# A change to a kernel

A Trainium2 kernel in Tile for eight cores. Each change is traced through the code before it is run; then its result is given, and at the end why.

## The inputs

From the reference program:

~~~python
D_MODEL = 1024
BATCH = 1
SEQ = 1024
DEPTH = 1
D_MIX = D_MODEL
D_SSM = D_MIX // 2
D_ATTN = D_MIX // 2
SSM_GROUP_CH = 16
SSM_GROUPS = D_SSM // SSM_GROUP_CH
SSM_STATE = 64
HEAD_DIM = 64
N_HEADS = D_ATTN // HEAD_DIM
KV_HEADS = 2
Q_PER_KV = N_HEADS // KV_HEADS
WINDOW = 128
BLOCK = 128
D_PLE = 256
EPS = 1e-6
SPLIT_SIZES = (D_SSM, D_SSM, N_HEADS * HEAD_DIM, KV_HEADS * HEAD_DIM, KV_HEADS * HEAD_DIM, D_ATTN)
SPLIT_IDX = tuple(int(s) for s in np.cumsum(SPLIT_SIZES)[:-1])
D_IN = sum(SPLIT_SIZES)
kernel_name = "hymba_s5_swa_sink_alibi_layer"
_first_inputs = setup_float32
_narrow_inputs = setup_float32
~~~

The reference program's inputs, by name, type and shape, before any split over the cores:

~~~text
x: bfloat16 [1, 1024, 1024]
p: bfloat16 [1, 1, 1024, 256]
pre_norm_g: bfloat16 [1, 1024]
w_in: bfloat16 [1, 1024, 2304]
ssm_lam_re: bfloat16 [1, 32, 64]
ssm_lam_im: bfloat16 [1, 32, 64]
ssm_log_step: bfloat16 [1, 32]
ssm_b_re: bfloat16 [1, 32, 64, 16]
ssm_b_im: bfloat16 [1, 32, 64, 16]
ssm_c_re: bfloat16 [1, 32, 16, 64]
ssm_c_im: bfloat16 [1, 32, 16, 64]
ssm_d: bfloat16 [1, 512]
ssm_w_glu: bfloat16 [1, 512, 512]
ssm_b_glu: bfloat16 [1, 512]
attn_sinks: bfloat16 [1, 8]
w_out: bfloat16 [1, 1024, 1024]
post_norm_g: bfloat16 [1, 1024]
pl_w_proj: bfloat16 [1, 256, 1024]
pl_w_gate: bfloat16 [1, 1024, 1024]
pl_b_gate: bfloat16 [1, 1024]
~~~

## The kernel

This version passes the check below. Parts that the changes do not touch are left out, as marked.

~~~python
# ... lines 1 to 3 stand in the diff
import concourse.tile as tile
from concourse.replica_groups import (
    CoreAddress,
    get_dma_mask_from_physical,
    logical_to_physical_core_id,
)
ACT = mybir.ActivationFunctionType
ALU = mybir.AluOpType
AX = mybir.AxisListType
BF = mybir.dt.bfloat16
F32 = mybir.dt.float32
# ... lines 15 to 20 stand in the diff
    return {
        "x": (None, C8, None),
        "ssm_lam_re": (None, C8, None),
        "ssm_lam_im": (None, C8, None),
        "ssm_log_step": (None, C8),
        "ssm_b_re": (None, C8, None, None),
        "ssm_b_im": (None, C8, None, None),
        "ssm_c_re": (None, C8, None, None),
        "ssm_c_im": (None, C8, None, None),
        "ssm_d": (None, C8),
        "attn_sinks": (None, C8),
    }
def _consts():
    bf = ml_dtypes.bfloat16
    cb = np.zeros((128, 392), np.float32)
    cb[:, 0:128] = np.eye(128)
    lp = np.arange(128)
    cb[:, 128:256] = (lp[None, :] // 16) >= (lp[:, None] // 16)
    ch = np.arange(64)
    cb[0:64, 256:384] = (lp[None, :] % 16) == (ch[:, None] % 16)
    cb[0:64, 384:388] = (ch[:, None] // 16) == np.arange(4)[None, :]
    cf = np.zeros((128, 288), np.float32)
    cf[:, 0:128] = np.arange(128)[None, :]
    cf[:, 128:152] = np.array(list(range(7, -1, -1)) + list(range(-7, 1)) + list(range(1, 9)))[None, :]
    im = (np.arange(128) >= 64).astype(np.float32)
    cf[:, 152] = 0.25 + 0.25 * im
    cf[:, 153] = 0.5 + 0.25 * im
    cf[:, 154] = 0.5 * (1 - im)
    cf[:, 155] = 1 - 2 * im
    cf[:, 156] = -0.5
    cf[:, 157] = np.e
    cf[:, 160:288] = (np.arange(128) > 0)[None, :]
    q = np.arange(128)[:, None]
    s = np.arange(256)[None, :]
    dist = q + 128 - s
    ok = (dist >= 0) & (dist < 128)
    hb = np.stack([np.where(ok, -(2.0 ** -(h + 1)) * dist, -1e30) for h in range(8)])
    return cb.astype(bf), cf, hb.astype(np.float32).astype(bf)
def kernel(tc, ins, outs):
    nc = tc.nc
    cb_np, cf_np, hb_np = _consts()
# ... lines 62 to 194 stand in the diff
                V.tensor_sub(dst, src, r[:])
            f1 = T([128, 4], F32, "f1")
            frac(f1[:], wt[:], "f1r")
            f8a = T([128, 4], F32, "f8a")
            V.tensor_scalar(f8a[:], f1[:], 8.0, None, ALU.mult)
            f8 = T([128, 4], F32, "f8")
# ... lines 201 to 241 stand in the diff
            V.tensor_mul(T1[:], mag[:], sn[:, 96:192].rearrange("p (g k) -> p g k", g=4))
            def t4(name):
                return T([128, 4], F32, name)
            em, u1 = t4("em"), t4("u1")
            V.tensor_scalar(u1[:], th[:], -1.0, 1.0, ALU.mult, ALU.add)
            V.reciprocal(u1[:], u1[:])
            V.scalar_tensor_tensor(em[:], th[:], 2.0, u1[:], ALU.mult, ALU.mult)
            cm = t4("cm")
            V.tensor_mul(cm[:], shn[:], shn[:])
            V.tensor_scalar(cm[:], cm[:], -2.0, None, ALU.mult)
            nr, ni = t4("nr"), t4("ni")
            V.scalar_tensor_tensor(nr[:], cm[:], 1.0, em[:], ALU.add, ALU.mult)
            V.tensor_add(nr[:], nr[:], cm[:])
            V.scalar_tensor_tensor(ni[:], em[:], 1.0, s1n[:], ALU.add, ALU.mult)
# ... lines 256 to 263 left out
            V.tensor_add(qr[:], qr[:], q2[:])
            V.tensor_mul(qr[:], qr[:], den[:])
            V.tensor_mul(qi[:], ni[:], lamr)
            V.tensor_mul(q2[:], nr[:], lami)
            V.tensor_sub(qi[:], qi[:], q2[:])
            V.tensor_mul(qi[:], qi[:], den[:])
            qrb = qr[:].unsqueeze(2).to_broadcast([128, 4, 16])
            qib = qi[:].unsqueeze(2).to_broadcast([128, 4, 16])
            bbr, bbi, bt = (T([128, 4, 16], F32, n) for n in ("bbr", "bbi", "bt"))
            V.tensor_mul(bbr[:], bre[:], qrb)
            V.tensor_mul(bt[:], bim[:], qib)
            V.tensor_sub(bbr[:], bbr[:], bt[:])
# ... lines 276 to 309 stand in the diff
            nc.tensor.matmul(pD[:], lhsT=Rm, rhs=dG[:], start=True, stop=True)
            dv = t4("dv")
            V.tensor_copy(dv[:], pD[:])
            pM = PM("pM", F32, (128, 4, 128))
# ... lines 314 to 399 stand in the diff
            V.tensor_copy(vn[:], pv[:])
            skf = T([128, 1], F32, "skf")
            V.tensor_copy(skf[:], sk[:])
            mx = T([128, 8], F32, "mx")
            sm = T([128, 8], F32, "sm")
            ri = T([128, 8], F32, "ri")
            es = T([128, 8], F32, "es")
            Pe = T([128, 8, 256], BF, "Pe")
            Pn = T([128, 8, 256], BF, "Pn")
            PTs = T([128, 8, 256], BF, "PTs")
            nc.vector.memset(Pe[:, 0, 0:128], 0.0)
            pO = None
            for hh in range(2):
                pS = PB(f"pS{hh}")
                pSv = pS[:].rearrange("p (b s) -> p b s", b=4)
                for b in range(4):
                    i = hh * 4 + b
                    lo = 128 if i == 0 else 0
                    ks = 0 if i == 0 else (i - 1) * 128
                    nc.tensor.matmul(pSv[:, b, lo:256], lhsT=ident, rhs=hb[:, lo:256], start=True, stop=False)
                    nc.tensor.matmul(pSv[:, b, lo:256], lhsT=qT[:, i * 128:i * 128 + 128], rhs=kT[:, ks:i * 128 + 128], start=False, stop=True)
                sl = slice(hh * 4, hh * 4 + 4)
                if hh == 0:
                    V.reduce_max(mx[:, 0:1], pSv[:, 0, 128:256], axis=AX.X)
                    V.reduce_max(mx[:, 1:4], pSv[:, 1:4, :], axis=AX.X)
                else:
                    V.reduce_max(mx[:, sl], pSv, axis=AX.X)
                V.tensor_scalar(mx[:, sl], mx[:, sl], skf[:], -1.0, ALU.max, ALU.mult)
                for b in range(4):
                    i = hh * 4 + b
                    lo = 128 if i == 0 else 0
                    nc.scalar.activation(Pe[:, i, lo:256], pSv[:, b, lo:256], ACT.Exp, bias=mx[:, i:i + 1], accum_out=sm[:, i:i + 1])
                nc.scalar.activation(es[:, sl], mx[:, sl], ACT.Exp, bias=skf[:])
                V.tensor_add(ri[:, sl], sm[:, sl], es[:, sl])
                V.reciprocal(ri[:, sl], ri[:, sl])
                for b in range(4):
# ... lines 436 to 442 stand in the diff
                            nc.tensor.transpose(pt[:, b, s * 128:s * 128 + 128], Pn[:, i, s * 128:s * 128 + 128], ident)
                    i0 = hh * 4 + b2 * 2
                    nc.scalar.copy(PTs[:, i0:i0 + 2, :], pt[:])
            pO = PB("pO")
            for i in range(8):
                if i > 0:
                    nc.tensor.matmul(pO[64:128, i * 128:i * 128 + 128], lhsT=vn[:, i - 1, :], rhs=PTs[:, i, 0:128], start=True, stop=False)
                nc.tensor.matmul(pO[64:128, i * 128:i * 128 + 128], lhsT=vn[:, i, :], rhs=PTs[:, i, 128:256], start=(i == 0), stop=True)
            at = T([128, 8, 128], BF, "at")
            V.tensor_tensor(at[64:128], pO[64:128, :].rearrange(lj, l=8), za[64:128], ALU.mult)
# ... lines 453 to 459 stand in the diff
            V.tensor_copy(pTt[:], pp_[:])
            pR = PB("pR")
            for k in range(2):
# ... lines 463 to 469 stand in the diff
                    nc.tensor.matmul(pG[:, go, :], lhsT=wgp[:, gi, go],
                                     rhs=gT[:, gi * 128:gi * 128 + 128], start=(gi == 0), stop=(gi == 3))
# ... lines 472 to 530 stand in the diff
~~~

## The check

Each version is built for the chip and then run in the instruction-level simulator with its race detector on. The run must end, and the outputs must be finite and agree with the reference within bounds. A version can fail by a data race, a semaphore race, a deadlock, NaN or inf, wrong values, a read of memory that it has not written, or a refusal by the build. The simulator fills memory that was never written with NaN and refuses most reads of bytes that still belong to an earlier tile. Tile gives a tile its slot at its first write; tiles of one tag take their slots in the order in which the code first writes them, while other ready work may be reordered; a deadlock over slots is found when the kernel is built.

## Change 1, to the kernel above

~~~diff
--- before.py
+++ after.py
@@ -1,3 +1,4 @@
+from contextlib import ExitStack
 import numpy as np
 import ml_dtypes
 from concourse import mybir, bass
@@ -15,6 +16,7 @@
 GROUP = [list(range(8))]
 C8 = ("core_a", "core_b", "hbm")
 EPS = 1e-6
+DEPTH = 4
 MAGIC = 12582912.0
 TWO_PI = 6.2831850
 def input_shard_spec():
@@ -62,133 +64,154 @@
     cb_d = nc.inline_tensor(cb_np, name="cst_bf")
     cf_d = nc.inline_tensor(cf_np, name="cst_f32")
     hb_d = nc.inline_tensor(hb_np, name="head_bias")
-    with tc.sbuf_pool(name="sb", bufs=1) as sb, tc.psum_pool(name="ps", bufs=1) as psp:
+    with tc.sbuf_pool(name="sb", bufs=1) as sb, tc.psum_pool(name="ps", bufs=1) as psp, ExitStack() as stack:
         def T(shape, dt, name):
             return sb.tile(shape, dt, name=name)
         def PB(name, dt=F32, shape=(128, 1024)):
             return psp.tile(list(shape), dt, name=name, tag="big", bufs=3)
         def PM(name, dt=F32, shape=(128, 512)):
             return psp.tile(list(shape), dt, name=name, tag="med", bufs=2)
-        pid = nc.sync.partition_id()
-        xs = T([128, 1024], BF, "xs")
-        nc.sync.dma_start(out=xs[:], in_=ins["x"][0])
-        cb = T([128, 392], BF, "cb")
-        nc.scalar.dma_start(out=cb[:], in_=cb_d[:, :])
-        ident, tri, Rm, Gm = cb[:, 0:128], cb[:, 128:256], cb[0:64, 256:384], cb[0:64, 384:388]
-        s1 = T([28, 128], BF, "s1")
-        nc.scalar.dma_start(out=s1[0:8, :], in_=ins["pre_norm_g"][0].rearrange("(k p) -> k p", p=128))
-        for h in range(2):
-            nc.gpsimd.dma_start(out=s1[8:12, h * 64:h * 64 + 64], in_=ins["ssm_lam_re"][0])
-            nc.gpsimd.dma_start(out=s1[12:16, h * 64:h * 64 + 64], in_=ins["ssm_lam_im"][0])
-        nc.gpsimd.dma_start(out=s1[16:20, :].rearrange("g (r p) -> g r p", r=8),
-                            in_=ins["ssm_b_glu"][0].rearrange("(r g p) -> g r p", r=8, g=4))
-        nc.gpsimd.dma_start(out=s1[20:28, :], in_=ins["post_norm_g"][0].rearrange("(k p) -> k p", p=128))
-        cf = T([128, 288], F32, "cf")
-        nc.scalar.dma_start(out=cf[:], in_=cf_d[:, :])
-        jtab, ktab, jmask = cf[:, 0:128], cf[:, 128:152], cf[:, 160:288]
-        offA, offB, offS, sgn, mhalf, eul = (cf[:, i:i + 1] for i in (152, 153, 154, 155, 156, 157))
+        V, A, P, S = nc.vector, nc.scalar, nc.gpsimd, nc.sync
+        pool_order = tc.manual_schedule(engines={mybir.EngineType.Pool})
+        stack.enter_context(pool_order)
+        fl = "p g j -> p (g j)"
+        lj = "p (j l) -> p l j"
+        pid = S.partition_id()
+        warm = T([128, 1], F32, "warm")
+        V.memset(warm[:], 0.0)
+        A.activation(warm[:], warm[:], ACT.Sin)
+        ls = T([128, 4], BF, "ls")
+        s1 = T([20, 128], BF, "s1")
         cst = T([128, 2, 64], BF, "cst")
-        ls = T([128, 4], BF, "ls")
         sk = T([128, 1], BF, "sk")
         dd = T([64, 1], BF, "dd")
         bre = T([128, 4, 16], BF, "bre")
         bim = T([128, 4, 16], BF, "bim")
-        nc.scalar.dma_start(out=ls[:], in_=ins["ssm_log_step"][0].partition_broadcast(128))
-        for h in range(2):
-            nc.scalar.dma_start(out=cst[0:64, h, :], in_=ins["ssm_c_re"][0].rearrange("g p n -> (g p) n"))
-            nc.scalar.dma_start(out=cst[64:128, h, :], in_=ins["ssm_c_im"][0].rearrange("g p n -> (g p) n"))
-            nc.gpsimd.dma_start(out=bre[h * 64:h * 64 + 64], in_=ins["ssm_b_re"][0].rearrange("g n p -> n g p"))
-            nc.gpsimd.dma_start(out=bim[h * 64:h * 64 + 64], in_=ins["ssm_b_im"][0].rearrange("g n p -> n g p"))
-        nc.gpsimd.dma_start(out=sk[:], in_=ins["attn_sinks"][0].partition_broadcast(128))
-        nc.gpsimd.dma_start(out=dd[:], in_=ins["ssm_d"][0].unsqueeze(1))
+        P.dma_start(out=ls[:], in_=ins["ssm_log_step"][0].partition_broadcast(128))
+        dup = lambda ap: ap.unsqueeze(1).to_broadcast([ap.shape[0], 2, ap.shape[1]])
+        P.dma_start(out=s1[8:12, :].rearrange("g (h n) -> g h n", h=2), in_=dup(ins["ssm_lam_re"][0]))
+        P.dma_start(out=s1[12:16, :].rearrange("g (h n) -> g h n", h=2), in_=dup(ins["ssm_lam_im"][0]))
+        xs = T([128, 1024], BF, "xs")
+        S.dma_start(out=xs[:], in_=ins["x"][0])
+        cb = T([128, 392], BF, "cb")
+        S.dma_start(out=cb[:], in_=cb_d[:, :])
+        ident, tri, Rm, Gm = cb[:, 0:128], cb[:, 128:256], cb[0:64, 256:384], cb[0:64, 384:388]
+        S.dma_start(out=s1[0:8, :], in_=ins["pre_norm_g"][0].rearrange("(k p) -> k p", p=128))
+        cf = T([128, 288], F32, "cf")
+        S.dma_start(out=cf[:], in_=cf_d[:, :])
+        jtab, ktab, jmask = cf[:, 0:128], cf[:, 128:152], cf[:, 160:288]
+        offA, offB, offS, sgn, mhalf, eul = (cf[:, i:i + 1] for i in (152, 153, 154, 155, 156, 157))
+        S.dma_start(out=s1[16:20, :].rearrange("g (r p) -> g r p", r=8),
+                    in_=ins["ssm_b_glu"][0].rearrange("(r g p) -> g r p", r=8, g=4))
         wv = ins["w_in"][0].rearrange("(k p) n -> p k n", p=128)
         w1 = T([128, 8, 128], BF, "w1")
         w2 = T([128, 8, 128], BF, "w2")
         w3 = T([128, 8, 128], BF, "w3")
-        nc.sync.dma_start(out=w1[:, :, 0:64], in_=wv[:, :, bass.ds(pid * 64, 64)])
-        nc.sync.dma_start(out=w1[:, :, 64:128], in_=wv[:, :, bass.ds(pid * 64 + 512, 64)])
-        nc.sync.dma_start(out=w2[:, :, 0:64], in_=wv[:, :, bass.ds(pid * 64 + 1024, 64)])
-        nc.sync.dma_start(out=w2[:, :, 64:128], in_=wv[:, :, bass.ds(pid * 64 + 1792, 64)])
+        S.dma_start(out=w1[:, :, 0:64], in_=wv[:, :, bass.ds(pid * 64, 64)])
+        S.dma_start(out=w1[:, :, 64:128], in_=wv[:, :, bass.ds(pid * 64 + 512, 64)])
+        S.dma_start(out=w2[:, :, 0:64], in_=wv[:, :, bass.ds(pid * 64 + 1024, 64)])
+        S.dma_start(out=w2[:, :, 64:128], in_=wv[:, :, bass.ds(pid * 64 + 1792, 64)])
         kvo = (pid >> 2) * 64
-        nc.sync.dma_start(out=w3[:, :, 0:64], in_=wv[:, :, bass.ds(kvo + 1536, 64)])
-        nc.sync.dma_start(out=w3[:, :, 64:128], in_=wv[:, :, bass.ds(kvo + 1664, 64)])
+        S.dma_start(out=w3[:, :, 0:64], in_=wv[:, :, bass.ds(kvo + 1536, 64)])
+        S.dma_start(out=w3[:, :, 64:128], in_=wv[:, :, bass.ds(kvo + 1664, 64)])
         hb = T([128, 256], BF, "hb")
-        nc.sync.dma_start(out=hb[:], in_=hb_d[bass.ds(pid, 1), :, :].rearrange("o q s -> q (o s)"))
         xT = T([128, 4, 8, 2, 128], BF, "xT")
         xr = T([128, 1024], BF, "xr")
         szT = T([128, 4, 128], BF, "szT")
         gT = T([128, 512], BF, "gT")
         atT = T([128, 4, 128], BF, "atT")
-        fin = T([128, 8, 1024], BF, "fin")
-        nc.gpsimd.memset(fin[:], 0.0)
+        NP = 4
+        PW = 1024 // NP
+        fin = [T([128, 7, PW], BF, f"fin{c}") for c in range(NP)]
+        for c in range(NP):
+            V.memset(fin[c][:], 0.0)
+        lsf = T([128, 4], F32, "lsf")
+        V.tensor_copy(lsf[:], ls[:])
+        step = T([128, 4], F32, "step")
+        P.tensor_tensor(step[:], eul.to_broadcast([128, 4]), lsf[:], ALU.pow)
         sq = T([128, 1024], BF, "sq")
         ss = T([128, 1], F32, "ss")
-        nc.scalar.activation(sq[:], xs[:], ACT.Square, accum_out=ss[:])
         ms = T([128, 1], F32, "ms")
-        nc.vector.tensor_scalar(ms[:], ss[:], 1.0 / 1024, EPS, ALU.mult, ALU.add)
         rstd = T([128, 1], F32, "rstd")
-        nc.gpsimd.tensor_tensor(rstd[:], ms[:], mhalf, ALU.pow)
         xn = T([128, 1024], BF, "xn")
-        nc.vector.tensor_scalar(xn[:], xs[:], rstd[:], None, ALU.mult)
-        p1 = PM("p1", BF, (128, 28))
-        nc.tensor.transpose(p1[:], s1[:], ident[0:28, 0:28])
-        pT = T([128, 28], F32, "pT")
-        nc.vector.tensor_copy(pT[:], p1[:])
-        px = PM("px", BF, (128, 8, 128))
-        for k in range(8):
-            nc.tensor.transpose(px[:, k, :], xn[:, k * 128:k * 128 + 128], ident)
+        pT = T([128, 20], F32, "pT")
         xnT = T([128, 8, 128], BF, "xnT")
-        for h in range(2):
-            nc.vector.tensor_tensor(xnT[:, h * 4:h * 4 + 4, :], px[:, h * 4:h * 4 + 4, :],
-                                    pT[:, h * 4:h * 4 + 4].unsqueeze(2).to_broadcast([128, 4, 128]), ALU.mult)
+        with tc.high_priority():
+            A.activation(sq[:], xs[:], ACT.Square, accum_out=ss[:])
+            V.tensor_scalar(ms[:], ss[:], 1.0 / 1024, EPS, ALU.mult, ALU.add)
+            P.tensor_tensor(rstd[:], ms[:], mhalf, ALU.pow)
+            p1 = PM("p1", BF, (128, 20))
+            nc.tensor.transpose(p1[:], s1[:], ident[0:20, 0:20])
+            V.tensor_copy(pT[:], p1[:])
+            V.tensor_scalar(xn[:], xs[:], rstd[:], None, ALU.mult)
+            px = PM("px", BF, (128, 8, 128))
+            for k in range(8):
+                nc.tensor.transpose(px[:, k, :], xn[:, k * 128:k * 128 + 128], ident)
+            for h in range(4):
+                if h % 2 == 0:
+                    V.tensor_tensor(xnT[:, h * 2:h * 2 + 2, :], px[:, h * 2:h * 2 + 2, :],
+                                    pT[:, h * 2:h * 2 + 2].unsqueeze(2).to_broadcast([128, 2, 128]), ALU.mult)
+                else:
+                    for k in (2 * h, 2 * h + 1):
+                        A.activation(xnT[:, k, :], px[:, k, :], ACT.Copy, scale=pT[:, k:k + 1])
         with tc.collective(replica_groups=GROUP,
-                           shared_outs=[t[:] for t in (xT, xr, szT, gT, atT, fin)], sems=9) as cc:
-            for i in range(4):
-                n = cc.remote_dma_broadcast_einops(
-                    xT[:, i].rearrange("p s k t -> p s (k t)"), xnT[:, 2 * i:2 * i + 2, :].rearrange("p k t -> p (k t)"),
-                    remote_sem=cc.sems[i], repeat="R p f -> S p R f")
-                cc.wait_inc(cc.sems[i], n, acquire=[xT[:, i]])
-            last_x = cc.last_trigger
-            n = cc.remote_dma_broadcast_einops(xr[:], xs[:], remote_sem=cc.sems[4], rearrange="R (j S) f -> S (R j) f")
-            cc.wait_inc(cc.sems[4], n, acquire=[xr[:]])
+                           shared_outs=[t[:] for t in (xT, xr, szT, gT, atT, *fin)], sems=8 + NP) as cc:
+            with tc.high_priority():
+                for i in range(4):
+                    n = cc.remote_dma_broadcast_einops(
+                        xT[:, i].rearrange("p s k t -> p s (k t)"), xnT[:, 2 * i:2 * i + 2, :].rearrange("p k t -> p (k t)"),
+                        remote_sem=cc.sems[i], repeat="R p f -> S p R f")
+                    cc.wait_inc(cc.sems[i], n, acquire=[xT[:, i]])
+                last_x = cc.last_trigger
+                n = cc.remote_dma_broadcast_einops(xr[:], xs[:], remote_sem=cc.sems[4], rearrange="R (j S) f -> S (R j) f")
+                cc.wait_inc(cc.sems[4], n, acquire=[xr[:]])
+            P.dma_start(out=cst[0:64], in_=dup(ins["ssm_c_re"][0].rearrange("g p n -> (g p) n")))
+            P.dma_start(out=cst[64:128], in_=dup(ins["ssm_c_im"][0].rearrange("g p n -> (g p) n")))
+            for h in range(2):
+                P.dma_start(out=bre[h * 64:h * 64 + 64], in_=ins["ssm_b_re"][0].rearrange("g n p -> n g p"))
+                P.dma_start(out=bim[h * 64:h * 64 + 64], in_=ins["ssm_b_im"][0].rearrange("g n p -> n g p"))
+            P.dma_start(out=sk[:], in_=ins["attn_sinks"][0].partition_broadcast(128))
+            P.dma_start(out=dd[:], in_=ins["ssm_d"][0].unsqueeze(1))
+            loads = []
             def after_x(i):
                 tc.add_manual_dep(i.ins, last_x.ins.name, mybir.DependencyInfo(
                     mybir.DependencyClass.Sync, mybir.DependencyReason.DATA), reason="after the x exchange")
+                if len(loads) >= DEPTH:
+                    tc.add_manual_dep(i.ins, loads[-DEPTH].ins.name, mybir.DependencyInfo(
+                        mybir.DependencyClass.Sync, mybir.DependencyReason.DATA), reason="few loads ahead of the exchanges")
+                loads.append(i)
             wg = T([128, 4, 512], BF, "wg")
             wgv = ins["ssm_w_glu"][0].rearrange("(r g p) n -> g r p n", r=8, g=4)
             wo = T([128, 8, 1024], BF, "wo")
             wov = ins["w_out"][0].rearrange("(h r g p) n -> h g r p n", h=2, r=8, g=4)
+            after_x(S.dma_start(out=hb[:], in_=hb_d[bass.ds(pid, 1), :, :].rearrange("o q s -> q (o s)")))
             for g in range(4):
-                after_x(nc.sync.dma_start(out=wg[:, g, :], in_=wgv[g].rearrange("r p n -> r p n")))
+                after_x(S.dma_start(out=wg[:, g, :], in_=wgv[g].rearrange("r p n -> r p n")))
+            prw = T([128, 256], BF, "prw")
+            after_x(S.dma_start(out=prw[:], in_=ins["p"][0, 0].rearrange("(j l) d -> l j d", l=8)[bass.ds(pid, 1)].rearrange("l j d -> j (l d)")))
+            wp = T([128, 2, 1024], BF, "wp")
+            after_x(S.dma_start(out=wp[:], in_=ins["pl_w_proj"][0].rearrange("(k p) n -> p k n", p=128)))
+            bgt = T([1, 1024], BF, "bgt")
+            after_x(S.dma_start(out=bgt[:], in_=ins["pl_b_gate"][:, :]))
+            pgb = T([128, 1024], BF, "pgb")
+            after_x(S.dma_start(out=pgb[:], in_=ins["post_norm_g"][0].partition_broadcast(128)))
             for h in (1, 0):
                 for g in range(4):
-                    after_x(nc.sync.dma_start(out=wo[:, h * 4 + g, :], in_=wov[h, g]))
-            prw = T([128, 256], BF, "prw")
-            after_x(nc.sync.dma_start(out=prw[:], in_=ins["p"][0, 0].rearrange("(j l) d -> l j d", l=8)[bass.ds(pid, 1)].rearrange("l j d -> j (l d)")))
-            wp = T([128, 2, 1024], BF, "wp")
-            after_x(nc.sync.dma_start(out=wp[:], in_=ins["pl_w_proj"][0].rearrange("(k p) n -> p k n", p=128)))
-            bgt = T([1, 1024], BF, "bgt")
-            after_x(nc.sync.dma_start(out=bgt[:], in_=ins["pl_b_gate"][:, :]))
-            pgb = T([128, 1024], BF, "pgb")
-            after_x(nc.sync.dma_start(out=pgb[:], in_=ins["post_norm_g"][0].partition_broadcast(128)))
+                    after_x(S.dma_start(out=wo[:, h * 4 + g, :], in_=wov[h, g]))
             wgt = T([128, 8, 1024], BF, "wgt")
             for k in range(8):
-                after_x(nc.sync.dma_start(out=wgt[:, k, :], in_=ins["pl_w_gate"][0, k * 128:k * 128 + 128, :]))
-            wgp = T([128, 4, 4, 128], BF, "wgp")
-            for gi in range(4):
-                nc.gpsimd.tensor_copy(wgp[:, gi].rearrange("k g (r p) -> k g r p", r=8),
-                                      wg[:, gi, :].rearrange("k (r g p) -> k g r p", r=8, g=4))
-            V = nc.vector
-            step = T([128, 4], F32, "step")
-            lsf = T([128, 4], F32, "lsf")
-            V.tensor_copy(lsf[:], ls[:])
-            nc.gpsimd.tensor_tensor(step[:], eul.to_broadcast([128, 4]), lsf[:], ALU.pow)
+                after_x(S.dma_start(out=wgt[:, k, :], in_=ins["pl_w_gate"][0, k * 128:k * 128 + 128, :]))
             lamr, lami = pT[:, 8:12], pT[:, 12:16]
             av = T([128, 4], F32, "av")
             V.tensor_mul(av[:], lamr, step[:])
             wt = T([128, 4], F32, "wt")
             V.tensor_mul(wt[:], lami, step[:])
             V.tensor_scalar(wt[:], wt[:], float(1.0 / (2 * np.pi)), None, ALU.mult)
+            kb = ktab.unsqueeze(1).to_broadcast([128, 4, 24])
+            ak = T([128, 4, 24], F32, "ak")
+            V.tensor_tensor(ak[:], av[:].unsqueeze(2).to_broadcast([128, 4, 24]), kb, ALU.mult)
+            mag = T([128, 4, 24], F32, "mag")
+            P.tensor_tensor(mag[:].rearrange("p g k -> p (g k)"), eul.to_broadcast([128, 96]), ak[:].rearrange("p g k -> p (g k)"), ALU.pow)
             def frac(dst, src, name):
                 r = T(list(src.shape), F32, name)
                 V.tensor_scalar(r[:], src, MAGIC, -MAGIC, ALU.add, ALU.add)
@@ -201,41 +224,20 @@
             frac(f8[:], f8a[:], "f8r")
             ang = T([128, 1216], F32, "ang")
             kf = T([128, 4, 24], F32, "kf")
-            kb = ktab.unsqueeze(1).to_broadcast([128, 4, 24])
             V.tensor_tensor(kf[:], f1[:].unsqueeze(2).to_broadcast([128, 4, 24]), kb, ALU.mult)
             kff = kf[:].rearrange("p g k -> p (g k)")
             V.tensor_scalar(ang[:, 0:96], kff, offA, None, ALU.add)
             V.tensor_scalar(ang[:, 96:192], kff, offB, None, ALU.add)
-            jf = T([128, 4, 128], F32, "jf")
-            jb = jtab.unsqueeze(1).to_broadcast([128, 4, 128])
-            nc.gpsimd.tensor_tensor(jf[:], f8[:].unsqueeze(2).to_broadcast([128, 4, 128]), jb, ALU.mult)
-            jff = jf[:].rearrange("p g j -> p (g j)")
-            V.tensor_scalar(ang[:, 192:704], jff, 0.25, None, ALU.add)
-            V.tensor_scalar(ang[:, 704:1216], jff, offS, None, ALU.add)
             frc = ang
             frac(frc[:, 0:192], ang[:, 0:192], "frA")
-            frac(frc[:, 192:1216], ang[:, 192:1216], "frB")
-            ak = T([128, 4, 24], F32, "ak")
-            V.tensor_tensor(ak[:], av[:].unsqueeze(2).to_broadcast([128, 4, 24]), kb, ALU.mult)
-            mag = T([128, 4, 24], F32, "mag")
-            nc.scalar.activation(mag[:], ak[:], ACT.Exp)
-            a8 = T([128, 4], F32, "a8")
-            V.tensor_scalar(a8[:], av[:], 8.0, None, ALU.mult)
-            nc.gpsimd.tensor_tensor(a8[:], eul.to_broadcast([128, 4]), a8[:], ALU.pow)
-            Atab = T([128, 4, 128], F32, "Atab")
-            nc.gpsimd.tensor_tensor(Atab[:], a8[:].unsqueeze(2).to_broadcast([128, 4, 128]),
-                                    jmask.unsqueeze(1).to_broadcast([128, 4, 128]), ALU.mult)
+            sn = T([128, 1216], F32, "sn")
+            A.activation(sn[:, 0:192], frc[:, 0:192], ACT.Sin, scale=TWO_PI)
+            s1n = T([128, 4], F32, "s1n")
+            A.activation(s1n[:], f1[:], ACT.Sin, scale=TWO_PI)
+            shn = T([128, 4], F32, "shn")
+            A.activation(shn[:], f1[:], ACT.Sin, scale=TWO_PI / 2)
             th = T([128, 4], F32, "th")
-            nc.scalar.activation(th[:], av[:], ACT.Tanh, scale=0.5)
-            sn = T([128, 1216], F32, "sn")
-            nc.scalar.activation(sn[:, 0:192], frc[:, 0:192], ACT.Sin, scale=TWO_PI)
-            s1n = T([128, 4], F32, "s1n")
-            nc.scalar.activation(s1n[:], f1[:], ACT.Sin, scale=TWO_PI)
-            shn = T([128, 4], F32, "shn")
-            nc.scalar.activation(shn[:], f1[:], ACT.Sin, scale=TWO_PI / 2)
-            nc.scalar.activation(sn[:, 192:1216], frc[:, 192:1216], ACT.Sin, scale=TWO_PI)
-            Ct = sn[:, 192:704].rearrange("p (g j) -> p g j", g=4)
-            St = sn[:, 704:1216].rearrange("p (g j) -> p g j", g=4)
+            A.activation(th[:], av[:], ACT.Tanh, scale=0.5)
             T0 = T([128, 4, 24], F32, "T0")
             T1 = T([128, 4, 24], F32, "T1")
             V.tensor_mul(T0[:], mag[:], sn[:, 0:96].rearrange("p (g k) -> p g k", g=4))
@@ -276,34 +278,55 @@
             V.tensor_mul(bbi[:], bim[:], qrb)
             V.tensor_mul(bt[:], bre[:], qib)
             V.tensor_add(bbi[:], bbi[:], bt[:])
+            def outer(dst, A_, ta, B_, tb, k0, nk, op, eng, name):
+                sh = [128, nk, 16]
+                for g in range(4):
+                    x1 = sb.tile([128, 16, 16], F32, name=f"{name}x{g}", tag="ox" + ("p" if eng is P else "v"), bufs=2)[:, 0:nk, :]
+                    x2 = sb.tile([128, 16, 16], F32, name=f"{name}y{g}", tag="oy" + ("p" if eng is P else "v"), bufs=2)[:, 0:nk, :]
+                    eng.tensor_tensor(x1, A_[:, g, :].unsqueeze(1).to_broadcast(sh), ta[:, g, k0:k0 + nk].unsqueeze(2).to_broadcast(sh), ALU.mult)
+                    eng.tensor_tensor(x2, B_[:, g, :].unsqueeze(1).to_broadcast(sh), tb[:, g, k0:k0 + nk].unsqueeze(2).to_broadcast(sh), ALU.mult)
+                    eng.tensor_tensor(dst[:, g, 0:nk, :], x1, x2, op)
+            ET = T([128, 4, 8, 16], BF, "ET")
+            outer(ET, bbr, T0, bbi, T1, 0, 8, ALU.add, V, "et")
+            pE = PM("pE", BF, (128, 4, 128))
+            for g in range(4):
+                nc.tensor.transpose(pE[:, g, :], ET[:, g].rearrange("p l q -> p (l q)"), ident)
+            E0 = T([128, 4, 128], BF, "E0")
+            V.tensor_copy(E0[:], pE[:])
+            E1 = T([128, 4, 128], BF, "E1")
+            A.copy(E1[:, :, 0:64], pE[:, :, 64:128])
+            A.copy(E1[:, :, 64:128], pE[:, :, 0:64])
+            jf = T([128, 4, 128], F32, "jf")
+            jb = jtab.unsqueeze(1).to_broadcast([128, 4, 128])
+            V.tensor_tensor(jf[:], f8[:].unsqueeze(2).to_broadcast([128, 4, 128]), jb, ALU.mult)
+            jff = jf[:].rearrange("p g j -> p (g j)")
+            V.tensor_scalar(ang[:, 192:704], jff, 0.25, None, ALU.add)
+            V.tensor_scalar(ang[:, 704:1216], jff, offS, None, ALU.add)
+            frac(frc[:, 192:704], ang[:, 192:704], "frB")
+            frac(frc[:, 704:1216], ang[:, 704:1216], "frC")
+            A.activation(sn[:, 192:704], frc[:, 192:704], ACT.Sin, scale=TWO_PI)
+            A.activation(sn[:, 704:1216], frc[:, 704:1216], ACT.Sin, scale=TWO_PI)
+            Ct = sn[:, 192:704].rearrange("p (g j) -> p g j", g=4)
+            St = sn[:, 704:1216].rearrange("p (g j) -> p g j", g=4)
+            sel = T([64, 4, 240], BF, "sel")
+            V.memset(sel[:], 0.0)
+            V.tensor_copy(sel[:, :, 112:128], ident[0:64, 0:64].rearrange("c (g p) -> c g p", g=4))
+            Atab = T([128, 4, 128], F32, "Atab")
+            P.tensor_tensor(Atab[:], mag[:, :, 23:24].to_broadcast([128, 4, 128]),
+                            jmask.unsqueeze(1).to_broadcast([128, 4, 128]), ALU.mult)
+            oc = T([128, 4, 128], BF, "oc")
+            os_ = T([128, 4, 128], BF, "os_")
+            V.memset(oc[:], 0.0)
+            V.memset(os_[:], 0.0)
             pc_ = PM("pc_", BF, (128, 128))
             nc.tensor.transpose(pc_[:], cst[:].rearrange("p a n -> p (a n)"), ident)
             cT = T([128, 2, 4, 16], F32, "cT")
             V.tensor_copy(cT[:].rearrange("p a g q -> p (a g q)"), pc_[:])
             cS = T([128, 2, 4, 16], F32, "cS")
             V.tensor_scalar(cS[:], cT[:], sgn, None, ALU.mult)
-            def outer(dst, A, ta, B, tb, k0, nk, op, eng, name):
-                sh = [128, nk, 16]
-                for g in range(4):
-                    x1 = sb.tile([128, 16, 16], F32, name=f"{name}x{g}", tag="ox" + ("p" if eng is nc.gpsimd else "v"), bufs=2)[:, 0:nk, :]
-                    x2 = sb.tile([128, 16, 16], F32, name=f"{name}y{g}", tag="oy" + ("p" if eng is nc.gpsimd else "v"), bufs=2)[:, 0:nk, :]
-                    eng.tensor_tensor(x1, A[:, g, :].unsqueeze(1).to_broadcast(sh), ta[:, g, k0:k0 + nk].unsqueeze(2).to_broadcast(sh), ALU.mult)
-                    eng.tensor_tensor(x2, B[:, g, :].unsqueeze(1).to_broadcast(sh), tb[:, g, k0:k0 + nk].unsqueeze(2).to_broadcast(sh), ALU.mult)
-                    eng.tensor_tensor(dst[:, g, 0:nk, :], x1, x2, op)
-            ET = T([128, 4, 8, 16], BF, "ET")
-            outer(ET, bbr, T0, bbi, T1, 0, 8, ALU.add, V, "et")
             GF = T([128, 4, 16, 16], BF, "GF")
-            outer(GF, cS[:, 0], T0, cS[:, 1], T1, 8, 16, ALU.add, nc.gpsimd, "gf")
+            outer(GF, cS[:, 0], T0, cS[:, 1], T1, 8, 16, ALU.add, P, "gf")
             Fs = T([128, 4, 8, 16], BF, "Fs")
-            outer(Fs, cT[:, 1], T0, cT[:, 0], T1, 16, 8, ALU.subtract, V, "fs")
-            pE = PM("pE", BF, (128, 4, 128))
-            for g in range(4):
-                nc.tensor.transpose(pE[:, g, :], ET[:, g].rearrange("p l q -> p (l q)"), ident)
-            E0 = T([128, 4, 128], BF, "E0")
-            V.tensor_copy(E0[:], pE[:])
-            E1 = T([128, 4, 128], BF, "E1")
-            V.tensor_copy(E1[:, :, 0:64], pE[:, :, 64:128])
-            V.tensor_copy(E1[:, :, 64:128], pE[:, :, 0:64])
             dG = T([64, 4], BF, "dG")
             V.tensor_mul(dG[:], Gm, dd[:].to_broadcast([64, 4]))
             pD = PM("pD", F32, (128, 4))
@@ -314,86 +337,83 @@
             for g in range(4):
                 nc.tensor.matmul(pM[:, g, :], lhsT=ET[:, g].rearrange("p l q -> p (l q)"),
                                  rhs=GF[:, g, 0:8, :].rearrange("p l q -> p (l q)"), start=True, stop=True)
-            Mf = T([128, 4, 128], F32, "Mf")
-            V.tensor_tensor(Mf[:], pM[:], tri.unsqueeze(1).to_broadcast([128, 4, 128]), ALU.mult)
-            Mb = T([128, 4, 128], BF, "Mb")
-            for g in range(4):
-                V.scalar_tensor_tensor(Mb[:, g, :], ident, dv[:, g:g + 1], Mf[:, g, :], ALU.mult, ALU.add)
-            sel = T([64, 4, 240], BF, "sel")
-            nc.gpsimd.memset(sel[:], 0.0)
-            nc.gpsimd.tensor_copy(sel[:, :, 112:128], ident[0:64, 0:64].rearrange("c (g p) -> c g p", g=4))
             P1, P2, P3 = PB("P1"), PB("P2"), PB("P3")
-            def proj(P, w, i):
+            def proj(P_, w, i):
                 for kk in range(2):
                     k = 2 * i + kk
                     for h in range(2):
-                        nc.tensor.matmul(P[:, h * 512:h * 512 + 512], lhsT=w[:, k, :], rhs=xT[:, i, h * 4:h * 4 + 4, kk, :],
+                        nc.tensor.matmul(P_[:, h * 512:h * 512 + 512], lhsT=w[:, k, :], rhs=xT[:, i, h * 4:h * 4 + 4, kk, :],
                                          start=(k == 0), stop=(k == 7))
             for i in range(4):
                 proj(P1, w1, i)
                 proj(P2, w2, i)
-            for i in range(4):
-                proj(P3, w3, i)
-            lj = "p (j l) -> p l j"
             uS = T([64, 8, 128], BF, "uS")
-            V.tensor_copy(uS[:], P1[0:64, :].rearrange(lj, l=8))
-            zs = T([128, 8, 128], BF, "zs")
-            nc.scalar.activation(zs[64:128], P1[64:128, :].rearrange(lj, l=8), ACT.Silu)
-            n = cc.remote_dma_broadcast_einops(szT[:], zs[64:128], remote_sem=cc.sems[5],
-                                               rearrange="R (g p) S j -> S (R p) g j", sizes={"g": 4})
-            cc.wait_inc(cc.sems[5], n, acquire=[szT[:]])
-            qT = T([64, 1024], BF, "qT")
-            V.tensor_scalar(qT[:], P2[0:64, :], 0.125, None, ALU.mult)
-            za = T([128, 8, 128], BF, "za")
-            nc.scalar.activation(za[64:128], P2[64:128, :].rearrange(lj, l=8), ACT.Silu)
-            kT = T([64, 1024], BF, "kT")
-            vT = T([128, 1024], BF, "vT")
-            V.tensor_copy(kT[:], P3[0:64, :])
-            nc.scalar.copy(vT[64:128, :], P3[64:128, :])
+            uSv = uS[:].rearrange("p l j -> p j l")
+            P1v = P1[0:64, :].rearrange("p (j l) -> p j l", l=8)
+            V.tensor_copy(uS[:, :, 0:64], P1[0:64, 0:512].rearrange(lj, l=8))
+            A.copy(uS[:, :, 64:128], P1[0:64, 512:1024].rearrange(lj, l=8))
             pU = PM("pU", F32, (128, 4, 128))
             for g in range(4):
                 for l in range(8):
                     nc.tensor.matmul(pU[:, g, :], lhsT=sel[:, g, 112 - 16 * l:240 - 16 * l], rhs=uS[:, l, :],
                                      start=(l == 0), stop=(l == 7))
             U = T([128, 4, 128], BF, "U")
-            V.tensor_copy(U[:], pU[:])
+            V.tensor_copy(U[:, 0:2], pU[:, 0:2])
+            A.copy(U[:, 2:4], pU[:, 2:4])
+            zs = T([128, 8, 128], BF, "zs")
+            A.activation(zs[64:128], P1[64:128, :].rearrange(lj, l=8), ACT.Silu)
+            za = T([128, 8, 128], BF, "za")
+            A.activation(za[64:128], P2[64:128, :].rearrange(lj, l=8), ACT.Silu)
+            n = cc.remote_dma_broadcast_einops(szT[:], zs[64:128], remote_sem=cc.sems[5],
+                                               rearrange="R (g p) S j -> S (R p) g j", sizes={"g": 4})
+            cc.wait_inc(cc.sems[5], n, acquire=[szT[:]])
+            for i in range(4):
+                proj(P3, w3, i)
+            qT = T([64, 1024], BF, "qT")
+            A.activation(qT[:], P2[0:64, :], ACT.Copy, scale=0.125)
+            kT = T([64, 1024], BF, "kT")
+            vT = T([128, 1024], BF, "vT")
+            V.tensor_copy(kT[:], P3[0:64, :])
+            A.copy(vT[64:128, :], P3[64:128, :])
             pV = PM("pV", F32, (128, 4, 128))
             pW = PM("pW", F32, (128, 4, 128))
-            for g in range(4):
-                nc.tensor.matmul(pV[:, g, :], lhsT=E0[:, g, :], rhs=U[:, g, :], start=True, stop=True)
-            for g in range(4):
-                nc.tensor.matmul(pW[:, g, :], lhsT=E1[:, g, :], rhs=U[:, g, :], start=True, stop=True)
             v1 = T([128, 4, 128], F32, "v1")
             v2 = T([128, 4, 128], F32, "v2")
-            V.tensor_tensor(v1[:], pV[:], Ct, ALU.mult)
-            V.tensor_tensor(v2[:], pW[:], St, ALU.mult)
-            V.tensor_add(v1[:], v1[:], v2[:])
             om = T([128, 4, 128], F32, "om")
-            fl = "p g j -> p (g j)"
-            V.tensor_tensor_scan(om[:].rearrange(fl), Atab[:].rearrange(fl), v1[:].rearrange(fl), 0.0, ALU.mult, ALU.add)
-            oc = T([128, 4, 128], BF, "oc")
-            os_ = T([128, 4, 128], BF, "os_")
-            nc.gpsimd.memset(oc[:], 0.0)
-            nc.gpsimd.memset(os_[:], 0.0)
-            V.tensor_tensor(oc[:, :, 1:128], om[:, :, 0:127], Ct[:, :, 0:127], ALU.mult)
-            V.tensor_tensor(os_[:, :, 1:128], om[:, :, 0:127], St[:, :, 0:127], ALU.mult)
+            for hg in range(2):
+                gs = slice(2 * hg, 2 * hg + 2)
+                for g in (2 * hg, 2 * hg + 1):
+                    nc.tensor.matmul(pV[:, g, :], lhsT=E0[:, g, :], rhs=U[:, g, :], start=True, stop=True)
+                for g in (2 * hg, 2 * hg + 1):
+                    nc.tensor.matmul(pW[:, g, :], lhsT=E1[:, g, :], rhs=U[:, g, :], start=True, stop=True)
+                V.tensor_tensor(v1[:, gs], pV[:, gs], Ct[:, gs], ALU.mult)
+                V.tensor_tensor(v2[:, gs], pW[:, gs], St[:, gs], ALU.mult)
+                V.tensor_add(v1[:, gs], v1[:, gs], v2[:, gs])
+                V.tensor_tensor_scan(om[:, gs].rearrange(fl), Atab[:, gs].rearrange(fl), v1[:, gs].rearrange(fl), 0.0, ALU.mult, ALU.add)
+                V.tensor_tensor(oc[:, gs, 1:128], om[:, gs, 0:127], Ct[:, gs, 0:127], ALU.mult)
+                V.tensor_tensor(os_[:, gs, 1:128], om[:, gs, 0:127], St[:, gs, 0:127], ALU.mult)
+            outer(Fs, cT[:, 1], T0, cT[:, 0], T1, 16, 8, ALU.subtract, V, "fs")
+            Mf = T([128, 4, 128], F32, "Mf")
+            V.tensor_tensor(Mf[:], pM[:], tri.unsqueeze(1).to_broadcast([128, 4, 128]), ALU.mult)
+            Mb = T([128, 4, 128], BF, "Mb")
+            for g in range(4):
+                V.scalar_tensor_tensor(Mb[:, g, :], ident, dv[:, g:g + 1], Mf[:, g, :], ALU.mult, ALU.add)
             pY = PM("pY", F32, (128, 4, 128))
-            for g in range(4):
-                nc.tensor.matmul(pY[:, g, :], lhsT=Mb[:, g, :], rhs=U[:, g, :], start=True, stop=False)
-                nc.tensor.matmul(pY[:, g, :], lhsT=GF[:, g, 8:16, :].rearrange("p l q -> p (l q)"), rhs=oc[:, g, :], start=False, stop=False)
-                nc.tensor.matmul(pY[:, g, :], lhsT=Fs[:, g].rearrange("p l q -> p (l q)"), rhs=os_[:, g, :], start=False, stop=True)
-            pYf = pY[:].rearrange(fl)
-            y2 = T([128, 512], F32, "y2")
-            nc.scalar.activation(y2[:], pYf, ACT.Square)
-            V.tensor_scalar(y2[:], y2[:], 0.044715, 1.0, ALU.mult, ALU.add)
-            V.tensor_tensor(y2[:], y2[:], pYf, ALU.mult)
-            y3 = T([128, 512], F32, "y3")
-            nc.scalar.activation(y3[:], y2[:], ACT.Tanh, scale=0.7978845608028654)
-            gS = T([128, 512], BF, "gS")
-            V.scalar_tensor_tensor(gS[:], y3[:], 1.0, pYf, ALU.add, ALU.mult)
-            n = cc.remote_dma_broadcast_einops(gT[:], gS[:], remote_sem=cc.sems[6], rearrange="R (S p) f -> S (R p) f")
+            y2 = T([128, 4, 128], F32, "y2")
+            gS = T([128, 4, 128], BF, "gS")
+            for hg in range(2):
+                gs = slice(2 * hg, 2 * hg + 2)
+                for g in (2 * hg, 2 * hg + 1):
+                    nc.tensor.matmul(pY[:, g, :], lhsT=Mb[:, g, :], rhs=U[:, g, :], start=True, stop=False)
+                    nc.tensor.matmul(pY[:, g, :], lhsT=GF[:, g, 8:16, :].rearrange("p l q -> p (l q)"), rhs=oc[:, g, :], start=False, stop=False)
+                    nc.tensor.matmul(pY[:, g, :], lhsT=Fs[:, g].rearrange("p l q -> p (l q)"), rhs=os_[:, g, :], start=False, stop=True)
+                A.activation(y2[:, gs], pY[:, gs], ACT.Square)
+                V.scalar_tensor_tensor(y2[:, gs].rearrange(fl), y2[:, gs].rearrange(fl), 1.0 / 0.044715, pY[:, gs].rearrange(fl), ALU.add, ALU.mult)
+                A.activation(y2[:, gs], y2[:, gs], ACT.Tanh, scale=0.7978845608028654 * 0.044715)
+                V.scalar_tensor_tensor(gS[:, gs].rearrange(fl), y2[:, gs].rearrange(fl), 1.0, pY[:, gs].rearrange(fl), ALU.add, ALU.mult)
+            n = cc.remote_dma_broadcast_einops(gT[:], gS[:].rearrange(fl), remote_sem=cc.sems[6], rearrange="R (S p) f -> S (R p) f")
             cc.wait_inc(cc.sems[6], n, acquire=[gT[:]])
-            pv = PM("pv", BF, (128, 8, 64))
+            pv = PB("pv", BF, (128, 8, 64))
             for i in range(8):
                 nc.tensor.transpose(pv[:, i, :], vT[64:128, i * 128:i * 128 + 128], ident[64:128, 64:128])
             vn = T([128, 8, 64], BF, "vn")
@@ -436,7 +456,7 @@
                     i = hh * 4 + b
                     V.tensor_scalar(Pn[:, i, :], Pe[:, i, :], ri[:, i:i + 1], None, ALU.mult)
                 for b2 in range(2):
-                    pt = PM(f"pt{hh}{b2}", BF, (128, 2, 256))
+                    pt = PB(f"pt{hh}{b2}", BF, (128, 2, 256))
                     for b in range(2):
                         i = hh * 4 + b2 * 2 + b
                         for s in range(2):
@@ -453,7 +473,11 @@
             n = cc.remote_dma_broadcast_einops(atT[:], at[64:128], remote_sem=cc.sems[7],
                                                rearrange="R (g p) S j -> S (R p) g j", sizes={"g": 4})
             cc.wait_inc(cc.sems[7], n, acquire=[atT[:]])
-            pp_ = PM("pp_", BF, (128, 2, 128))
+            wgp = T([128, 4, 4, 128], BF, "wgp")
+            for gi in range(4):
+                V.tensor_copy(wgp[:, gi].rearrange("k g (r p) -> k g r p", r=8),
+                              wg[:, gi, :].rearrange("k (r g p) -> k g r p", r=8, g=4))
+            pp_ = PB("pp_", BF, (128, 2, 128))
             for k in range(2):
                 nc.tensor.transpose(pp_[:, k, :], prw[:, k * 128:k * 128 + 128], ident)
             pTt = T([128, 2, 128], BF, "pTt")
@@ -463,7 +487,24 @@
                 for h in range(2):
                     nc.tensor.matmul(pR[:, h * 512:h * 512 + 512], lhsT=pTt[:, k, :], rhs=wp[:, k, h * 512:h * 512 + 512], start=(k == 0), stop=(k == 1))
             pr = T([128, 1024], BF, "pr")
-            nc.scalar.activation(pr[:], pR[:], ACT.Copy, scale=0.5)
+            A.activation(pr[:], pR[:], ACT.Copy, scale=0.5)
+            xp = T([128, 1024], F32, "xp")
+            V.tensor_add(xp[:], pr[:], xr[:])
+            pxr = PB("pxr", BF, (128, 8, 128))
+            for k in range(8):
+                nc.tensor.transpose(pxr[:, k, :], xr[:, k * 128:k * 128 + 128], ident)
+            xrT = T([128, 8, 128], BF, "xrT")
+            A.copy(xrT[:], pxr[:])
+            one = T([1, 128], BF, "one")
+            V.memset(one[:], 1.0)
+            pXW = PB("pXW")
+            for h in range(2):
+                nc.tensor.matmul(pXW[:, h * 512:h * 512 + 512], lhsT=one[:], rhs=bgt[:, h * 512:h * 512 + 512], start=True, stop=False)
+            for k in range(8):
+                for h in range(2):
+                    nc.tensor.matmul(pXW[:, h * 512:h * 512 + 512], lhsT=xrT[:, k, :], rhs=wgt[:, k, h * 512:h * 512 + 512], start=False, stop=(k == 7))
+            xW = T([128, 1024], F32, "xW")
+            A.copy(xW[:], pXW[:])
             pG = PM("pG", F32, (128, 4, 128))
             for go in range(4):
                 for gi in range(4):
@@ -472,59 +513,69 @@
             bgl = T([128, 4], F32, "bgl")
             V.tensor_scalar(bgl[:], pT[:, 16:20], 0.5, None, ALU.mult)
             tg = T([128, 4, 128], BF, "tg")
-            for go in range(4):
-                nc.scalar.activation(tg[:, go, :], pG[:, go, :], ACT.Tanh, scale=0.25, bias=bgl[:, go:go + 1])
             gz = T([128, 512], BF, "gz")
             V.scalar_tensor_tensor(gz[:], gT[:], 0.25, szT[:].rearrange(fl), ALU.mult, ALU.mult)
             sT = T([128, 512], BF, "sT")
-            V.scalar_tensor_tensor(sT[:], tg[:].rearrange(fl), 1.0, gz[:], ALU.add, ALU.mult)
+            for go in range(4):
+                A.activation(tg[:, go, :], pG[:, go, :], ACT.Tanh, scale=0.25, bias=bgl[:, go:go + 1])
+                sl = slice(go * 128, go * 128 + 128)
+                V.scalar_tensor_tensor(sT[:, sl], tg[:, go], 1.0, gz[:, sl], ALU.add, ALU.mult)
             pX = PB("pX")
-            for gi, kk in enumerate([4, 5, 6, 7, 0, 1, 2, 3]):
+            def outmm(kk, h):
                 lt = atT[:, kk - 4, :] if kk >= 4 else sT[:, kk * 128:kk * 128 + 128]
+                nc.tensor.matmul(pX[:, h * 512:h * 512 + 512], lhsT=lt, rhs=wo[:, kk, h * 512:h * 512 + 512], start=(kk == 4), stop=(kk == 3))
+            for kk in (4, 5, 6, 7):
                 for h in range(2):
-                    nc.tensor.matmul(pX[:, h * 512:h * 512 + 512], lhsT=lt, rhs=wo[:, kk, h * 512:h * 512 + 512], start=(gi == 0), stop=(gi == 7))
+                    outmm(kk, h)
             sq2 = T([128, 1024], BF, "sq2")
-            ss2 = T([128, 1], F32, "ss2")
-            nc.scalar.activation(sq2[:], pX[:], ACT.Square, accum_out=ss2[:])
-            V.tensor_scalar(ss2[:], ss2[:], 1.0 / 1024, EPS, ALU.mult, ALU.add)
+            ss2 = T([128, 2], F32, "ss2")
+            ss3 = T([128, 1], F32, "ss3")
             rs2 = T([128, 1], F32, "rs2")
-            nc.gpsimd.tensor_tensor(rs2[:], ss2[:], mhalf, ALU.pow)
-            hh_ = T([128, 1024], F32, "hh_")
-            V.scalar_tensor_tensor(hh_[:], pX[:], rs2[:], pgb[:], ALU.mult, ALU.mult)
-            hB = T([128, 1024], BF, "hB")
-            V.tensor_add(hB[:], hh_[:], xr[:])
-            V.tensor_add(hh_[:], hh_[:], xr[:])
+            mp = T([128, 1024], BF, "mp")
             hT = T([128, 8, 128], BF, "hT")
-            ph = PM("ph", BF, (128, 8, 128))
-            for k in range(8):
-                nc.tensor.transpose(ph[:, k, :], hB[:, k * 128:k * 128 + 128], ident)
-            nc.scalar.copy(hT[:, 0:4, :], ph[:, 0:4, :])
-            V.tensor_copy(hT[:, 4:8, :], ph[:, 4:8, :])
-            one = T([1, 128], BF, "one")
-            nc.vector.memset(one[:], 1.0)
-            pQ = PB("pQ")
-            ob = T([128, 1024], BF, "ob")
-            tq = T([128, 1024], BF, "tq")
+            hp = T([128, 1024], F32, "hp")
             for h in range(2):
                 hs = slice(h * 512, h * 512 + 512)
-                nc.tensor.matmul(pQ[:, hs], lhsT=one[:], rhs=bgt[:, hs], start=True, stop=False)
+                for kk in (0, 1, 2, 3):
+                    outmm(kk, h)
+                V.tensor_tensor(mp[:, hs], pX[:, hs], pgb[:, hs], ALU.mult)
+                A.activation(sq2[:, hs], pX[:, hs], ACT.Square, accum_out=ss2[:, h:h + 1])
+                ph = PM(f"ph{h}", BF, (128, 4, 128))
+                for k in range(4):
+                    nc.tensor.transpose(ph[:, k, :], mp[:, (h * 4 + k) * 128:(h * 4 + k) * 128 + 128], ident)
+                (A.copy if h == 0 else V.tensor_copy)(hT[:, h * 4:h * 4 + 4, :], ph[:])
+            V.tensor_add(ss3[:], ss2[:, 0:1], ss2[:, 1:2])
+            V.tensor_scalar(ss3[:], ss3[:], 1.0 / 1024, EPS, ALU.mult, ALU.add)
+            P.tensor_tensor(rs2[:], ss3[:], mhalf, ALU.pow)
+            V.scalar_tensor_tensor(hp[:], mp[:], rs2[:], xp[:], ALU.mult, ALU.add)
+            pQ = PB("pQ")
+            tq = T([128, 1024], BF, "tq")
+            ob = [T([128, PW], BF, f"ob{c}") for c in range(NP)]
+            ga = T([128, 1024], F32, "ga")
+            for c in range(NP):
+                cs = slice(c * PW, c * PW + PW)
                 for k in range(8):
-                    nc.tensor.matmul(pQ[:, hs], lhsT=hT[:, k, :], rhs=wgt[:, k, hs], start=False, stop=(k == 7))
-                nc.scalar.activation(tq[:, hs], pQ[:, hs], ACT.Tanh, scale=0.5)
-                V.scalar_tensor_tensor(tq[:, hs], tq[:, hs], 1.0, pr[:, hs], ALU.add, ALU.mult)
-                V.tensor_add(ob[:, hs], tq[:, hs], hh_[:, hs])
-            tot = 0
+                    nc.tensor.matmul(pQ[:, cs], lhsT=hT[:, k, :], rhs=wgt[:, k, cs], start=(k == 0), stop=(k == 7))
+                V.scalar_tensor_tensor(ga[:, cs], pQ[:, cs], rs2[:], xW[:, cs], ALU.mult, ALU.add)
+                A.activation(tq[:, cs], ga[:, cs], ACT.Tanh, scale=0.5)
+                V.tensor_mul(tq[:, cs], tq[:, cs], pr[:, cs])
+                V.tensor_add(ob[c][:], tq[:, cs], hp[:, cs])
+            ov = outs[0][0].rearrange("(j l) n -> j l n", l=8)
             for arm in tc.SwitchCoreId([mybir.EngineType.Pool], n=128):
                 rank = arm.logical % 8
                 tgt = CoreAddress.from_physical(logical_to_physical_core_id(arm.logical - rank, arm.node_id_4))
                 mask = get_dma_mask_from_physical(arm.pa.phys, arm.pa.phys - arm.pa.pnc + tgt.pnc)
-                for h in range(2):
-                    cc.remote_dma(fin[:, rank, h * 512:h * 512 + 512], ob[:, h * 512:h * 512 + 512], remote_sem=cc.sems[8],
-                                  pid=tgt.pnc, routing_id=tgt.rid, dma_engine_mask=mask)
                 if rank == 0:
                     inc = 0
-                    for r in range(8):
+                    for r in range(1, 8):
                         m = get_dma_mask_from_physical(arm.pa.phys - arm.pa.pnc + CoreAddress.from_physical(logical_to_physical_core_id(arm.logical + r, arm.node_id_4)).pnc, arm.pa.phys)
-                        inc += 2 * bin(m).count("1")
-                    cc.wait_inc(cc.sems[8], inc, acquire=[fin[:]])
-        nc.sync.dma_start(out=outs[0][0].rearrange("(j l) n -> j l n", l=8), in_=fin[:])
+                        inc += bin(m).count("1")
+                    for c in range(NP):
+                        cc.wait_inc(cc.sems[8 + c], inc, acquire=[fin[c][:]])
+                else:
+                    for c in range(NP):
+                        cc.remote_dma(fin[c][:, rank - 1, :], ob[c][:], remote_sem=cc.sems[8 + c],
+                                      pid=tgt.pnc, routing_id=tgt.rid, dma_engine_mask=mask)
+        for c in range(NP):
+            S.dma_start(out=ov[:, 0, c * PW:c * PW + PW], in_=ob[c][:])
+            S.dma_start(out=ov[:, 1:8, c * PW:c * PW + PW], in_=fin[c][:])
~~~

### Trace

1. Hunks in order.
 - Import and `DEPTH = 4`.
 - Load section: an `ExitStack` holds `manual_schedule` for Pool. `s1` shrinks from 28 to 20 rows. Broadcast sources replace paired DMAs. `fin` becomes four [128,7,256] tiles. `mag` moves to Pool `pow`.
 - Collective: `sems=8 + NP`, chained loads.
 - SSM: Sin tables split, `outer` moved, halves `hg`, in-place `y2`. `pM` is read later.
 - Attention: `pv`, `pt` and `pp_` move from tag "med" to "big".
 - Tail: `xp`, `xW`, `mp`, `hp` and `ga` replace `hh_` and `hB`. The gather uses four semaphores, and rank 0 stores its own `ob`.

2. Loads. `s1` rows 0:8, 8:12, 12:16 and 16:20 each have one DMA writer, so all 20 rows exist before `transpose(p1[:], s1[:], ident[0:20, 0:20])`. `dup` turns [4,64] into [4,2,64], matching `"g (h n) -> g h n"`; for `cst` it turns [64,64] into [64,2,64]. Only DMA sources repeat, never destinations. The printed readers of `pT` stop at 16:20. Lines 256 to 263 are left out and nothing is guessed about them.

3. Can the fixed Pool order lock? The printed order is: loads, `step`, `rstd`, x broadcasts with waits 0 to 4, later loads, `mag`, `Atab`, `GF`, z exchange, g exchange, attention exchange, `rs2`, arms. `step` needs `lsf`, fed by the first Pool DMA. `rstd` needs `ms`, from a Sync load. Each core sends exchange i before waiting for it, so peers cannot wait in a ring. `mag` needs `ak`, from `av`, whose inputs `pT` and `step` precede it. `GF` needs `cS`, fed by the `cst` DMAs issued earlier on Pool. `at` does not read `gT`. No backward edge appears.

4. Chained loads: the fifth waits for load 0, the sixth for load 1. All edges point backwards to earlier loads or to `last_x`; none is circular.

5. PSUM "med": two one-bank slots. First-write order is p1, px, pE, pc_, pD, pM, pU, pV, pW, pY, pG, ph0, ph1. At `pU`, `pM` still holds one slot. `pV` can take the slot of `pU` after both halves of `U`. `pW` then needs `pM` released by `V.tensor_tensor(Mf[:], pM[:], ...)`, which is written after the `v2` that reads `pW`. Is that a cycle? `Mf` depends only on `pM` and `tri`, and Vector is not in the manual set (`engines={mybir.EngineType.Pool}`). Ready `Mf` may therefore go ahead of blocked `v2`. If rotation gave `pV` the slot of `pM`, the same early `Mf` would release it.

6. "big": three 4 KiB slots, six banks, eight with "med". P1, P2, P3, then `pv` after `uS` and `zs` release P1. `pS0`, `pt00`, `pt01`, `pS1` and the rest follow, with readers ready in turn. At the tail `pXW` is copied to `xW`, `pX` is read by `mp` and `sq2`, and `pQ` takes a free slot. No holder needs a later tile.

7. Bank sharing. `pQ` columns 0:256 and 256:512 share a bank. The start at c=1 clears bits there. The Trainium skill's PSUM page says clearing removes bits, not data, and c=0 has finished accumulating, so its sums survive. Vector and Scalar both read `pE`, `pU`, `px` and each half of `pX`; Tile's same-bank tracking orders them. `pX` halves are separate 2 KiB banks: kk=4 starts each, kk=3 stops each.

8. SSM values. `ktab` index 23 is 8, so `mag[:, :, 23:24]` is e^(8a), formerly `a8`. Scan halves each begin with `Atab` zero at j=0, so the initial 0.0 is right for groups 0 and 2. `oc` column 0 comes from the memset. `(y² + 1/0.044715)·y` times `0.79788·0.044715` equals the former tanh argument.

9. Tail values. `xW` is bias plus xr·W. `ga = pQ·rs2 + xW` equals the former gate input, since rs2 is per output partition. `hp = mp·rs2 + pr + xr`, and tanh·pr plus `hp` equals the former (tanh+1)·pr plus residual. Only bf16 rounding of `mp` changes.

10. Gather. Rank r>0 writes `fin[c][:, rank - 1, :]` once per `sems[8 + c]`; rank 0 sums seven masks. Rank 1 fills row 0, rank 7 row 6, stored to `ov[:, 1:8]`. Indices 8 to 11 fit `sems=12`. On other ranks `fin` holds its memset, so the store reads finite bytes. Those ranks now put `ob` where zeros went; the printed lines do not state how their outputs are treated.

11. Legality: Pool gets no PSUM operand, and each Vector instruction has at most one PSUM input. `ACT.Copy` with a [128,1] scale is an ordinary pointer operand.

12. Space. If every name keeps a private slot, the main sums per partition are about: inputs and exchange buffers 53,728; with weights and `wgp` 103,392; through the SSM tables, `outer` slots (8,192) and `gS` 170,528; through `at` 186,048; through `ga` 220,736. The large added names in the tail are `xp`, `xW`, `hp`, `ga` at 4,096 each and `xrT`, `mp` at 2,048. `fin`, `y3`, `hh_` and `hB` return about 10 KiB. Active SBUF is 229,376. The Trainium skill's SBUF page gives about 208 KiB, 212,992, after descriptor scratch; on that reading the sum is 7,744 over. The former version stands near 210,460 on the same reading.

13. Does step 12 settle it? Tile places tiles from their lifetimes at first write, and many large names die early (`ang`, `w1`, `xT`, the Sin tables) before the tail names are written. Whether distinct names share bytes is not printed, so the sum is a live risk, not a certain refusal.

14. Weighing: ordering, semaphores, banks and algebra close. The riskiest new access is `pW` behind the late read of `pM`, closed by `Mf` being free to issue early on Vector. The remaining danger is a refusal for space. The forecast is a narrow pass.

Verdict before the run: it passes the check (chance of passing: 60 in 100).

### Result

The version was refused by the build.

~~~text
ValueError: Not enough space for pool "sb" with 215.5 kb per partition, max_allocated=0 in MemoryType.SB. There was 207.8740234375 kb per partition left
Pool allocated at kernel.py:67
~~~

## Trying a fix

Step 12 found this fault; step 13 wrongly discounted it. Pool "sb" asks 215.5 kb, or 220,672 bytes, and 207.8740234375 kb, or 212,863, is left: 7,809 over. Aliasing `hp` to `xp` and `ga` to `xW`, each last read by the instruction that would overwrite it, frees 8,192.

~~~diff
--- before.py
+++ after.py
@@ -534,5 +534,5 @@
             mp = T([128, 1024], BF, "mp")
             hT = T([128, 8, 128], BF, "hT")
-            hp = T([128, 1024], F32, "hp")
+            hp = xp
             for h in range(2):
                 hs = slice(h * 512, h * 512 + 512)
@@ -552,5 +552,5 @@
             tq = T([128, 1024], BF, "tq")
             ob = [T([128, PW], BF, f"ob{c}") for c in range(NP)]
-            ga = T([128, 1024], F32, "ga")
+            ga = xW
             for c in range(NP):
                 cs = slice(c * PW, c * PW + PW)
~~~

The pool falls to 212,480 bytes, 383 under the space left. Both new writes name exactly the elements their own instruction reads, as `y2` already does, and each `cs` slice of `xW` is disjoint. The margin is thin if something outside the pool needs space. The refusal may also have hidden a slot deadlock around `pW` and `pM`, or a race or wrong sum in the shared banks of `pQ`. Chance of passing: 77 in 100.

The patched version passed the check.

The run confirms that the space fault is cured. It also bears out that no deadlock around `pW` and `pM`, and no race or wrong sum in `pQ`, lay behind the refusal; the patched version was not run on a chip. No part of the change is given up: `hp` and `ga` keep their values but overwrite `xp` and `xW`. `sq2` could likewise have taken the bytes of `sq`; no run tested that.

## Why change 1 failed

The build could not place pool `sb`. The rule that decides it shows in the code: `T` calls `sb.tile(shape, dt, name=name)` in a pool opened with `bufs=1`, so each name keeps a private slot whatever its lifetime. The refused total agrees with it. Before the change the same sum stood near 210,460, by step 12, which fitted.

On a chip. The build refuses this version, so no program exists and nothing reaches a chip.

The trace in hindsight. Step 13 went wrong. Step 12 had already reached 220,736, within 64 bytes of the build's total. Step 13 then set the sum aside: "Whether distinct names share bytes is not printed".

The code bears on it directly. `T` passes only a name into a pool with `bufs=1`, while the sharing tiles carry an explicit `tag=`, as in `tag="big", bufs=3` and the `outer` slots. Slot assignment at first write reuses slots inside one tag; it does not lend the bytes of `ang` to `ga`. Step 12's own figure for the former kernel fitted with private slots and supported that reading.

Step 14's "a narrow pass" rested on that dismissal, and it named `pW` as the riskiest access, though the space sum was the open one. The patched version built and ran with the `pW` order of step 5 unchanged.

The last sentence of step 9 is also false. The bf16 rounding of `hB` is gone, and `tq` now rounds tanh times `pr` where it rounded (tanh + 1) times `pr`. The patched run stayed within the bounds, so this did not decide the result.

To carry over. When a change adds named tiles to a `bufs=1` pool near the limit, add up every distinct name as a private slot and every tag as its `bufs` slots of its largest tile; lifetimes that do not overlap give nothing back unless the code makes the tiles share bytes, as by a shared tag, a reused tile or `offset=`.
